# A change to a kernel

A Trainium2 kernel in Tile for eight cores. Each change is traced through the code before it is run; then its result is given, and at the end why.

## The reference

~~~python
import math
import jax, jax.numpy as jnp
from jax import lax
import numpy as np
D_MODEL = 1024
BATCH = 1
SEQ = 512
DEPTH = 1
HEAD_DIM = 64
N_HEADS_A = 8
N_HEADS_B = 8
WIDTH_A = N_HEADS_A * HEAD_DIM
WIDTH_B = N_HEADS_B * HEAD_DIM
ROPE_DIM = HEAD_DIM // 4
ROPE_THETA = 500000.0
IDX_HEADS = 8
IDX_DIM = 64
TOPK_MAX = 256
BLOCK_Q = 128
D_FF = 4 * D_MODEL
EPS = 1e-6
IN_SPLITS = (WIDTH_A, WIDTH_A, WIDTH_A,
             WIDTH_B, WIDTH_B, WIDTH_B,
             IDX_HEADS * IDX_DIM, IDX_DIM,
             IDX_HEADS,
             D_MODEL, D_MODEL)
IN_COLS = sum(IN_SPLITS)
kernel_name = "hybrid_dsa_stickbreaking_sqrelu_block"
def rmsnorm(x, g):
    x32 = x.astype(jnp.float32)
    y = x32 * lax.rsqrt(jnp.mean(x32 * x32, axis=-1, keepdims=True) + EPS)
    return (y * g.astype(jnp.float32)).astype(x.dtype)
def rope_tables(seq_len):
    pos = jnp.arange(seq_len, dtype=jnp.float32)
    inv_freq = ROPE_THETA ** (-jnp.arange(0, ROPE_DIM, 2, dtype=jnp.float32) / ROPE_DIM)
    ang = pos[:, None] * inv_freq[None, :]
    return jnp.cos(ang), jnp.sin(ang)
def partial_rope(x, cos, sin):
    half = ROPE_DIM // 2
    x1 = x[..., :half]
    x2 = x[..., half:ROPE_DIM]
    cos = cos.astype(x.dtype)
    sin = sin.astype(x.dtype)
    return jnp.concatenate([x1 * cos - x2 * sin, x2 * cos + x1 * sin, x[..., ROPE_DIM:]], axis=-1)
def to_blocks(a, nblk):
    return a.reshape((a.shape[0], nblk, BLOCK_Q) + a.shape[2:]).swapaxes(0, 1)
def from_blocks(a):
    a = a.swapaxes(0, 1)
    return a.reshape((a.shape[0], a.shape[1] * a.shape[2]) + a.shape[3:])
def token_mixers(q_a, k_a, v_a, q_b, k_b, v_b, q_i, k_i, w_i):
    L = q_a.shape[1]
    nblk = L // BLOCK_Q
    topk = min(TOPK_MAX, L // 4)
    f32 = jnp.float32
    key_pos = jnp.arange(L, dtype=jnp.int32)
    scale = HEAD_DIM ** -0.5
    idx_scale = (IDX_DIM ** -0.5) * (IDX_HEADS ** -0.5)
    def block_fn(args):
        qa, qi, wi, qb, t0 = args
        t = t0 + jnp.arange(BLOCK_Q, dtype=jnp.int32)
        rel = jax.nn.relu(jnp.einsum('bqhd,bsd->bqhs', qi, k_i).astype(f32))
        isc = jnp.einsum('bqhs,bqh->bqs', rel, wi.astype(f32)) * idx_scale
        causal = key_pos[None, :] <= t[:, None]
        isc = jnp.where(causal[None], isc, -jnp.inf)
        _, sel = lax.top_k(isc, topk)
        valid = sel <= t[None, :, None]
        kg = jax.vmap(lambda kb, ib: kb[ib])(k_a, sel)
        vg = jax.vmap(lambda vb, ib: vb[ib])(v_a, sel)
        logit = jnp.einsum('bqhd,bqkhd->bqhk', qa, kg).astype(f32) * scale
        logit = jnp.where(valid[:, :, None, :], logit, -jnp.inf)
        p = jax.nn.softmax(logit, axis=-1).astype(vg.dtype)
        oa = jnp.einsum('bqhk,bqkhd->bqhd', p, vg)
        z = jnp.einsum('bqhd,bshd->bhqs', qb, k_b).astype(f32) * scale
        strict = (key_pos[None, :] < t[:, None])[None, None]
        log_1mb = jnp.where(strict, jax.nn.log_sigmoid(-z), 0.0)
        after = lax.cumsum(log_1mb, axis=3, reverse=True) - log_1mb
        att = jnp.where(strict, jnp.exp(jax.nn.log_sigmoid(z) + after), 0.0)
        ob = jnp.einsum('bhqs,bshd->bqhd', att.astype(v_b.dtype), v_b)
        return oa, ob
    starts = jnp.arange(nblk, dtype=jnp.int32) * BLOCK_Q
    oa, ob = lax.map(block_fn, (to_blocks(q_a, nblk), to_blocks(q_i, nblk),
                                to_blocks(w_i, nblk), to_blocks(q_b, nblk), starts))
    return from_blocks(oa), from_blocks(ob)
def setup_float32(seed: int = 0) -> dict:
    key = jax.random.key(0)
    ks = jax.random.split(key, 16)
    f32 = jnp.float32
    nrm = lambda k, shape, fan_in: jax.random.normal(k, shape, f32) * (fan_in ** -0.5)
    gain = lambda k: 1.0 + 0.05 * jax.random.normal(k, (DEPTH, D_MODEL), f32)
    return {
        "x": jax.random.normal(ks[0], (BATCH, SEQ, D_MODEL), f32),
        "c": jax.random.normal(ks[1], (BATCH, D_MODEL), f32),
        "w_ada": nrm(ks[2], (DEPTH, D_MODEL, 6 * D_MODEL), D_MODEL),
        "b_ada": 0.01 * jax.random.normal(ks[3], (DEPTH, 6 * D_MODEL), f32),
        "g_pre_mix": gain(ks[4]),
        "w_in": nrm(ks[5], (DEPTH, D_MODEL, IN_COLS), D_MODEL),
        "w_up_a": nrm(ks[6], (DEPTH, WIDTH_A, D_MODEL), WIDTH_A),
        "w_up_b": nrm(ks[7], (DEPTH, WIDTH_B, D_MODEL), WIDTH_B),
        "w_out": nrm(ks[8], (DEPTH, D_MODEL, D_MODEL), D_MODEL),
        "g_post_mix": gain(ks[9]),
        "g_pre_ffn": gain(ks[10]),
        "w_ff1": nrm(ks[11], (DEPTH, D_MODEL, D_FF), D_MODEL),
        "w_ff2": nrm(ks[12], (DEPTH, D_FF, D_MODEL), D_FF),
        "g_post_ffn": gain(ks[13]),
    }
def reference_float32(x, c, w_ada, b_ada, g_pre_mix, w_in, w_up_a, w_up_b, w_out, g_post_mix,
              g_pre_ffn, w_ff1, w_ff2, g_post_ffn):
    B, L, D = x.shape
    cos, sin = rope_tables(L)
    cos_h, sin_h = cos[:, None, :], sin[:, None, :]
    split_at = list(np.cumsum(IN_SPLITS)[:-1])
    for l in range(DEPTH):
        mod = jax.nn.silu(c) @ w_ada[l] + b_ada[l]
        sh1, sc1, ga1, sh2, sc2, ga2 = [m[:, None, :] for m in jnp.split(mod, 6, axis=-1)]
        h = rmsnorm(x, g_pre_mix[l]) * (1.0 + sc1) + sh1
        proj = h @ w_in[l]
        qa, ka, va, qb, kb, vb, qi, ki, wi, gate_a, gate_b = jnp.split(proj, split_at, axis=-1)
        heads = lambda t, n: t.reshape(B, L, n, HEAD_DIM)
        qa = partial_rope(heads(qa, N_HEADS_A), cos_h, sin_h)
        ka = partial_rope(heads(ka, N_HEADS_A), cos_h, sin_h)
        va = heads(va, N_HEADS_A)
        qb, kb, vb = heads(qb, N_HEADS_B), heads(kb, N_HEADS_B), heads(vb, N_HEADS_B)
        qi = partial_rope(qi.reshape(B, L, IDX_HEADS, IDX_DIM), cos_h, sin_h)
        ki = partial_rope(ki, cos, sin)
        oa, ob = token_mixers(qa, ka, va, qb, kb, vb, qi, ki, wi)
        ya = oa.reshape(B, L, WIDTH_A) @ w_up_a[l]
        yb = ob.reshape(B, L, WIDTH_B) @ w_up_b[l]
        merged = jax.nn.sigmoid(gate_a) * ya + jax.nn.sigmoid(gate_b) * yb
        y = merged @ w_out[l]
        x = x + ga1 * rmsnorm(y, g_post_mix[l])
        h = rmsnorm(x, g_pre_ffn[l]) * (1.0 + sc2) + sh2
        u = jax.nn.relu(h @ w_ff1[l])
        y = (u * u) @ w_ff2[l]
        x = x + ga2 * rmsnorm(y, g_post_ffn[l])
    return x
_drawn_inputs = setup_float32
def setup_float32(seed=0):
    import zlib
    import numpy as np
    out = dict(_drawn_inputs(seed))
    spreads = {}
    factors = {'b_ada': 2.92}
    for name, (base, spread) in spreads.items():
        noise = np.random.default_rng([zlib.crc32(name.encode()), seed]).standard_normal(out[name].shape)
        drawn = base * np.exp(spread * noise) if base else spread * noise
        out[name] = __import__('jax').numpy.asarray(drawn.astype(out[name].dtype))
    for name, factor in factors.items():
        out[name] = (out[name] * factor).astype(out[name].dtype)
    return out
def setup_inputs():
    return {k: jnp.asarray(v).astype(jnp.bfloat16) for k, v in setup_float32(0).items()}
def reference(**inputs):
    out = reference_float32(**{k: v.astype(jnp.float32) for k, v in inputs.items()})
    return jax.tree.map(lambda v: v.astype(jnp.bfloat16), out)
~~~

## The kernel

This version passes the check below. Parts that the changes do not touch are left out, as marked.

~~~python
import numpy as np
import ml_dtypes
import concourse.bass as bass
import concourse.tile as tile
from concourse import mybir
AF = mybir.ActivationFunctionType
OP = mybir.AluOpType
AX = mybir.AxisListType
BF = mybir.dt.bfloat16
F32 = mybir.dt.float32
RG = [list(range(8))]
EPS = 1e-6
NEG = -1e30
bf16 = ml_dtypes.bfloat16
def input_shard_spec():
    R = ("core_a", "core_b", "hbm")
    return {
        "c": (None, R),
        "w_ada": (None, R, None),
        "w_ff1": (None, None, R),
        "w_ff2": (None, R, None),
    }
def _tables():
# ... lines 24 to 55 left out
    pack = np.concatenate([pack, perm], axis=1)
    return rot.astype(bf16), cs[0:80].astype(bf16), cm.astype(bf16), pack.astype(bf16), (p[:, None] % 32 == p[None, :] % 32).astype(np.float32)
def kernel(tc, ins, outs):
    nc = tc.nc
# ... lines 60 to 64 left out
    pack_d = nc.inline_tensor(pack_np, name="tbl_pack")
    dsum_d = nc.inline_tensor(dsum_np, name="tbl_dsum")
    x_d = ins["x"][0]
    win_d = ins["w_in"][0]
    ET = mybir.EngineType
    chain = []
    def dep(a, b, why):
        tc.add_manual_dep(
            a.ins, b.ins.name,
            mybir.DependencyInfo(mybir.DependencyClass.Sync, mybir.DependencyReason.DATA),
            reason=why,
        )
    def load(dst, src, after=None):
        i = nc.sync.dma_start(out=dst, in_=src)
        if after is not None:
            dep(i, after, "pace")
        if len(chain) >= 2:
            dep(i, chain[-2], "pace")
        chain.append(i)
        return i
    def coll(o, i, kind, pat):
        sem = cc.sems[len(used)]
        used.append(sem)
        n = cc.remote_dma_broadcast_einops(o, i, remote_sem=sem, **{kind: pat})
        cc.wait_inc(sem, n, acquire=[o])
    def kslices(src):
        return src.rearrange("(k p) c -> p k c", p=128)
    with tc.sbuf_pool(name="sb", bufs=1) as sb:
        cur_pool = [sb]
        def T(shape, dt, name, **kw):
            return cur_pool[0].tile(shape, dt, name=name, **kw)
        def M(shape, dt, name, **kw):
            return sb.tile(shape, dt, name=name, **kw)
# ... lines 98 to 100 left out
        pmg = sb.tile([128, 8, 16], F32, name="pmg")
        kkg = sb.tile([64, 8, 512], BF, name="kkg")
        qg = sb.tile([64, 8, 64], BF, name="qg")
        vag = sb.tile([128, 8, 4, 64], BF, name="vag")
        obg = sb.tile([64, 8, 64], BF, name="obg")
        gg = sb.tile([128, 8, 2, 64], BF, name="gg")
        pmbg = sb.tile([128, 8, 32], F32, name="pmbg")
        used = []
        cc_cm = tc.collective(replica_groups=RG, sems=7, shared_outs=[t[:] for t in (pmg, qg, kkg, vag, obg, gg, pmbg)])
        cc = cc_cm.__enter__()
        pid = nc.sync.partition_id()
        r64 = pid * 64
        pidv = nc.vector.partition_id()
        craw = M([128, 1], BF, "craw")
        nc.scalar.dma_start(out=craw[:], in_=ins["c"][0].rearrange("(p o) -> p o", o=1))
        xt = [sb1.tile([128, 1024], BF, name=f"xt{i}") for i in range(4)]
        wadaA = sb1.tile([128, 2048], BF, name="wadaA")
        pack = M([128, 9, 128], BF, "pack")
        nc.sync.dma_start(out=xt[0][:], in_=x_d[0:128, :])
        nc.scalar.dma_start(out=pack[:, 0:2, :], in_=pack_d[:, 0:256].rearrange("p (a c) -> p a c", a=2))
        nc.sync.dma_start(out=wadaA[:], in_=ins["w_ada"][0][:, 0:2048])
        for i in range(1, 4):
            nc.sync.dma_start(out=xt[i][:], in_=x_d[128 * i:128 * i + 128, :])
        ident, dd, d0, d1, ntri, nones, strict, bones, perm = (pack[:, i, :] for i in range(9))
        vecr = [M([64, 128], BF, f"vecr{i}") for i in range(2)]
        for v in vecr:
            nc.vector.memset(v[:], 0.0)
        b_ada = ins["b_ada"][0].rearrange("(a c) -> a c", c=128)
        nc.scalar.dma_start(out=vecr[0][0:48, :], in_=b_ada)
        for t, o_, nm in ((0, 48, "g_pre_mix"), (1, 0, "g_post_mix"), (1, 8, "g_pre_ffn"), (1, 16, "g_post_ffn")):
            (nc.gpsimd if t else nc.scalar).dma_start(out=vecr[t][o_:o_ + 8, :], in_=ins[nm][0].rearrange("(a c) -> a c", c=128))
        wq = M([128, 8, 584], BF, "wq")
        def load_wq(i, after=None):
            r = nc.sync.dma_start(out=wq[:, 2 * i:2 * i + 2, :], in_=kslices(win_d[256 * i:256 * i + 256, 3072:3656]))
            if after is not None:
                dep(r, after, "pace")
            return r
        load_wq(0)
        cs = M([80, 512], BF, "cs")
# ... lines 140 to 155 left out
        with tc.psum_pool(name="p1", bufs=1) as p1, tc.manual_schedule(engines={ET.PE, ET.Activation, ET.DVE}):
            pwarm = p1.tile([128, 512], F32, name="pwarm")
            def dummy(n):
                for _ in range(n):
                    nc.tensor.matmul(pwarm[:], warm[:, 0:128], warm[:], start=True, stop=True)
# ... lines 161 to 163 left out
            nc.scalar.activation(cden[:], craw[:], AF.Exp, scale=-1.0)
            nc.vector.tensor_scalar(cden[:], cden[:], 1.0, None, op0=OP.add)
            nc.vector.reciprocal(cden[:], cden[:])
            nc.vector.tensor_tensor(silu[:], craw[:], cden[:], op=OP.mult)
            rstd = M([128, 4], F32, "rstd")
            junk = sb1.tile([128, 1024], BF, name="junk")
            junk2 = sb1.tile([128, 1024], BF, name="junk2")
            xn = [sb1.tile([128, 1024], BF, name=f"xn{i}") for i in range(4)]
            tpb = [p1.tile([128, 2, 512], BF, name=f"tpb{i}") for i in range(4)]
            pmod = p1.tile([128, 16], F32, name="pmod")
            pvec = p1.tile([128, 128], BF, name="pvec")
            pm = M([128, 16], F32, "pm")
            def sumsq(i):
                if i != 2:
                    nc.scalar.activation(junk[:], xt[i][:], AF.Square, accum_out=ss[:, i:i + 1])
                else:
                    nc.vector.scalar_tensor_tensor(junk2[:], xt[i][:], 1.0, xt[i][:], op0=OP.mult, op1=OP.mult, accum_out=ss[:, i:i + 1])
            def norm(i):
                nc.scalar.activation(rstd[:, i:i + 1], ss[:, i:i + 1], AF.Ln, scale=1.0 / 1024, bias=eps[:])
                nc.scalar.activation(rstd[:, i:i + 1], rstd[:, i:i + 1], AF.Exp, scale=-0.5)
                nc.vector.tensor_scalar(xn[i][:], xt[i][:], rstd[:, i:i + 1], None, op0=OP.mult)
            def xpose(i):
                for d in range(8):
                    nc.tensor.transpose(tpb[d // 2][:, d % 2, 128 * i:128 * i + 128], xn[i][:, 128 * d:128 * d + 128], ident)
            def vecT(t):
                nc.tensor.transpose(pvec[:, 64 * t:64 * t + 64], vecr[t][:], ident[0:64, 0:64])
            def evac(eng, d, r=slice(0, 512)):
                src = tpb[d // 2][:, d % 2, r]
                if eng is nc.scalar:
                    eng.activation(hT[:, d, r], src, AF.Identity, scale=s1[:, d:d + 1], bias=modA[:, d:d + 1])
                else:
                    eng.tensor_scalar(hT[:, d, r], src, s1[:, d:d + 1], modA[:, d:d + 1], op0=OP.mult, op1=OP.add)
            dummy(7)
            sumsq(0)
            norm(0)
            for m in range(16):
                nc.tensor.matmul(pmod[:, m:m + 1], wadaA[:, 128 * m:128 * m + 128], silu[:], start=True, stop=True)
            pmc = nc.vector.tensor_copy(pm[:], pmod[:])
            coll(pmg[:], pm[:], "repeat", "R p f -> S p R f")
# ... lines 203 to 208 left out
            xpose(1)
            sumsq(3)
            nc.vector.tensor_copy(vecs[:, 0:64], pvec[:, 0:64])
            red = nc.vector.tensor_reduce(modA[:], pmg[:].rearrange("p r f -> p f r"), axis=AX.X, op=OP.add)
            nc.vector.tensor_tensor(modA[:], modA[:], vecs[:, 0:16], op=OP.add)
            nc.vector.scalar_tensor_tensor(s1[:], modA[:, 8:16], 1.0, vecs[:, 48:56], op0=OP.add, op1=OP.mult)
            norm(2)
            norm(3)
            xpose(2)
            xpose(3)
            vecT(1)
            dummy(2)
            for d in range(2):
                evac(nc.scalar, d, slice(0, 256))
            for d in range(2):
                evac(nc.scalar, d, slice(256, 512))
            for d in range(2, 4):
                evac(nc.scalar, d)
            for d in range(4, 8):
                evac(nc.vector, d)
            nc.vector.tensor_copy(vecs[:, 64:88], pvec[:, 64:88])
            nc.vector.tensor_copy(hTo[:, 0:4, :], hT[:, 0:4, bass.ds(pidv * 64, 64)])
            nc.vector.tensor_copy(hTo[:, 4:8, :], hT[:, 4:8, bass.ds(pidv * 64, 64)])
        sb1_cm.__exit__(None, None, None)
        load_wq(1, pmc)
        nc.sync.dma_start(out=cs[:], in_=cs_d[:, :])
        load_wq(2)
        chain.append(load_wq(3))
        nc.sync.dma_start(out=rot[:], in_=rot_d[:, :].rearrange("p (a c) -> p a c", a=2))
        nc.sync.dma_start(out=pack[:, 2:9, :], in_=pack_d[:, 256:1152].rearrange("p (a c) -> p a c", a=7))
        for h in range(2):
            nc.sync.dma_start(out=cm[64 * h:64 * h + 64, :], in_=cm_d[bass.ds(r64, 64), 256 * h:256 * h + 256])
        wqkb = M([128, 8, 128], BF, "wqkb")
        load(wqkb[:, :, 0:64], kslices(win_d[:, bass.ds(r64 + 1536, 64)]))
        load(wqkb[:, :, 64:128], kslices(win_d[:, bass.ds(r64 + 2048, 64)]))
        load(wka[:, :, 0:64], kslices(win_d[:, bass.ds(r64, 64)]))
        load(wka[:, :, 64:128], kslices(win_d[:, bass.ds(r64 + 512, 64)]))
        wvv = M([128, 8, 128], BF, "wvv")
        load(wvv[:, :, 0:64], kslices(win_d[:, bass.ds(r64 + 1024, 64)]))
        load(wvv[:, :, 64:128], kslices(win_d[:, bass.ds(r64 + 2560, 64)]))
        wga = M([128, 8, 128], BF, "wga")
        load(wga[:], kslices(win_d[:, bass.ds(pid * 128 + 3656, 128)]))
        wgb = M([128, 8, 128], BF, "wgb")
        load(wgb[:], kslices(win_d[:, bass.ds(pid * 128 + 4680, 128)]))
        wadaB = M([128, 4096], BF, "wadaB")
        for i in range(2):
            load(wadaB[:, 2048 * i:2048 * i + 2048], ins["w_ada"][0][:, 2048 + 2048 * i:4096 + 2048 * i])
        xr = M([128, 2, 256], BF, "xr")
        for j in range(4):
            nc.sync.dma_start(out=xr[32 * j:32 * j + 32, :, :], in_=x_d[bass.ds(r64, 64), 256 * j:256 * j + 256].rearrange("(a r) c -> r a c", a=2))
        wupb = M([128, 4, 1024], BF, "wupb")
        for i in range(2):
            load(wupb[:, 2 * i:2 * i + 2, :], kslices(ins["w_up_b"][0][256 * i:256 * i + 256, :]))
        nc.sync.dma_start(out=dsum[:], in_=dsum_d[:, :])
        wupa = M([128, 4, 1024], BF, "wupa")
        for i in range(2):
            load(wupa[:, 2 * i:2 * i + 2, :], kslices(ins["w_up_a"][0][256 * i:256 * i + 256, :]))
        wout = M([128, 8, 1024], BF, "wout")
        wf1 = M([128, 8, 512], BF, "wf1")
        wf2 = M([128, 4, 1024], BF, "wf2")
        load(wout[:, 0:2, :], kslices(ins["w_out"][0][0:256, :]))
        sb2_cm = tc.sbuf_pool(name="sb2", bufs=1, reuse_waits="tile")
        cur_pool[0] = sb2_cm.__enter__()
        p2_cm = tc.psum_pool(name="p2", bufs=1, reuse_waits="tile")
        p2 = p2_cm.__enter__()
        def bank(tag, bufs, dt=F32):
            return p2.tile([128, 512 if dt == F32 else 1024], dt, name="bank" + tag + ("b" if dt == BF else ""), tag=tag, bufs=bufs)
        W_ = lambda dt=F32: bank("w", 3, dt)
        Z_ = lambda: bank("z", 4)
        A_ = lambda: bank("a", 1)
        ms = tc.manual_schedule(engines={ET.PE, ET.Activation, ET.DVE, ET.Pool, ET.SP})
        ms.__enter__()
        KO = (4, 0, 1, 5, 6, 2, 7, 3)
        def proj(dst, w, ks=KO):
            for k in ks:
                nc.tensor.matmul(dst, w[:, k, :], hT[:, k, :], start=(k == KO[0]), stop=(k == KO[7]))
        for a in range(4):
            k = slice(2 * a, 2 * a + 2)
            nc.gpsimd.tensor_copy(wki[:, k, 0:64], wq[:, k, 512:576])
            nc.gpsimd.tensor_copy(wki[:, k, 64:72], wq[:, k, 520:528])
# ... lines 289 to 301 left out
        pk2 = A_()
        nc.tensor.matmul(pk2[:], dd[0:80, :], kk0[:], start=True, stop=True)
        kki = T([128, 512], BF, "kki")
        nc.scalar.copy(kki[:], pk2[:])
        pw = W_()
        for n, k in enumerate(KO):
            for e in range(2):
                nc.tensor.matmul(pw[64 * e:64 * e + 64, 0:8], hTo[:, k, :], wq[:, k, 576:584], start=(n == 0), stop=(n == 7), skip_group_check=True)
        wsc = T([128, 8], F32, "wsc")
        nc.scalar.copy(wsc[:], pw[:, 0:8])
        pq2 = Z_()
        for e in range(2):
            nc.tensor.matmul(pq2[:, 0:256], perm if e else ident, qr[:, e, :, :].rearrange("p t r -> p (t r)"), start=(e == 0), stop=(e == 1))
        qqi = T([128, 4, 64], BF, "qqi")
        nc.scalar.copy(qqi[:].rearrange("p t r -> p (t r)"), pq2[:, 0:256])
        dgw = T([128, 4, 128], BF, "dgw")
        for i, h in enumerate((1, 3, 4, 6)):
# ... lines 319 to 346 left out
        SA = T([128, 256], F32, "SA")
        SB = T([128, 256], F32, "SB")
        L = T([128, 128], F32, "L")
        cur, nxt = S0, SA
        Lsw = T([128, 128], F32, "Lsw")
        def swap(i, h):
            if i >= 0:
                nc.vector.tensor_copy(Lsw[64 * h:64 * h + 64, 8 * i:8 * i + 8], L[64 - 64 * h:128 - 64 * h, 8 * i:8 * i + 8])
# ... lines 355 to 378 left out
        for j in range(3, -1, -1):
            W = 512 - 128 * j
# ... lines 381 to 384 left out
        for j in range(4):
            W = 512 - 128 * j
# ... lines 387 to 389 left out
        def sp_abs(j):
            nc.scalar.activation(zc[j][:], pz[j][:, 0:512 - 128 * j], AF.Abs)
        def sp_relu(j):
            nc.scalar.activation(zs[j][:], pz[j][:, 0:512 - 128 * j], AF.Relu)
        def sp_exp(j):
            nc.scalar.activation(zc[j][:], zc[j][:], AF.Exp, scale=-1.0)
        def sp_ln(j):
            nc.scalar.activation(zc[j][:], zc[j][:], AF.Ln, bias=1.0)
            nc.gpsimd.tensor_tensor(sp[j][:], zc[j][:], zs[j][:], op=OP.add)
# ... lines 399 to 427 left out
        def gate_act(g):
            nc.scalar.activation(eg[:, g, :], pg[g][:], AF.Exp, scale=-1.0)
            nc.scalar.activation(eg[:, g, :], eg[:, g, :], AF.Ln, bias=1.0)
            nc.scalar.activation(sg[:, g, :], eg[:, g, :], AF.Exp, scale=-1.0)
        pg = [W_(), None]
        proj(pg[0][:], wga, KO[0:4])
        pka2 = A_()
        nc.tensor.matmul(pka2[:], ident, kr[:, 0, :], start=True, stop=False)
        nc.tensor.matmul(pka2[:], perm, kr[:, 1, :], start=False, stop=True)
        proj(pg[0][:], wga, KO[4:8])
        pvw = pvv[:].rearrange("p (t c) -> p t c", t=4)
        nc.scalar.copy(va[:], pvw[:, :, 0:64])
        nc.scalar.copy(vb[:], pvw[:, :, 64:128])
        sp_ln(0)
        kka = T([64, 512], BF, "kka")
        qqa = T([64, 512], BF, "qqa")
        nc.scalar.activation(qqa[:], pka2[0:64, :], AF.Copy, scale=0.125)
        nc.scalar.copy(kka[:], pka2[64:128, :])
        coll(qg[:], qqa[:].rearrange("p (s f) -> p s f", s=8), "rearrange", "R p S f -> S p R f")
        coll(kkg[:], kka[:], "repeat", "R p f -> S p R f")
# ... lines 448 to 451 left out
        for j in range(3, -1, -1):
            W = 512 - 128 * j
            nc.tensor.matmul(pz[j][:, 0:W], ntri, sp[j][:], start=False, stop=(j == 3), skip_group_check=True)
            for jj in range(j + 1, 4):
                o_ = 128 * (jj - j)
                nc.tensor.matmul(pz[j][:, o_:W], nones, sp[jj][:], start=False, stop=(jj == 3), skip_group_check=True)
            att[j] = T([128, W], BF, f"att{j}")
            nc.scalar.activation(att[j][:], pz[j][:, 0:W], AF.Exp)
        nc.scalar.activation(eg[:, 1, :], pg[1][:], AF.Exp, scale=-1.0)
        pmB = W_()
        for m in range(32):
            nc.tensor.matmul(pmB[:, m:m + 1], wadaB[:, 128 * m:128 * m + 128], silu[:], start=True, stop=True)
        pmb = T([128, 32], F32, "pmb")
        pob = A_()
        for j in range(4):
            nc.tensor.matmul(pob[0:64, 128 * j:512], vb[:, j, :], att[j][:], start=(j == 0), stop=(j == 3), skip_group_check=True)
        nc.scalar.activation(eg[:, 1, :], eg[:, 1, :], AF.Ln, bias=1.0)
        ob = T([64, 512], BF, "ob")
        obc = nc.scalar.copy(ob[:], pob[0:64, :])
        for i in range(1, 4):
            load(wout[:, 2 * i:2 * i + 2, :], kslices(ins["w_out"][0][256 * i:256 * i + 256, :]), obc if i == 1 else None)
        for i in range(2):
            load(wf1[:, 4 * i:4 * i + 4, :], kslices(ins["w_ff1"][0][512 * i:512 * i + 512, :]))
        for i in range(2):
            load(wf2[:, 2 * i:2 * i + 2, :], kslices(ins["w_ff2"][0][256 * i:256 * i + 256, :]))
        nc.scalar.copy(pmb[:], pmB[:, 0:32])
        nc.scalar.activation(sg[:, 1, :], eg[:, 1, :], AF.Exp, scale=-1.0)
        st = [M([128, 4], F32, f"st{a}") for a in range(2)]
        jka = M([128, 256], BF, "jka")
        jkd = M([128, 256], BF, "jkd")
        for a in range(2):
            nc.scalar.activation(jka[:], xr[:, a, :], AF.Square, accum_out=st[a][:, 3:4])
        coll(obg[:], ob[:].rearrange("p (s f) -> p s f", s=8), "rearrange", "R p S f -> S p R f")
        coll(pmbg[:], pmb[:], "repeat", "R p f -> S p R f")
        coll(gg[:], sg[:], "rearrange", "R p g (S f) -> S p R g f")
        oT = M([128, 4, 64], BF, "oT")
        tb = M([128, 8, 64], BF, "tb")
        pl = []
        for t in range(4):
            p_ = Z_()
            for e in range(2):
                nc.tensor.matmul(p_[64 * e:64 * e + 64, :], qg[:, 2 * t + e, :], kkg[:, 2 * t + e, :], start=True, stop=False, skip_group_check=True)
            pl.append(p_)
        pdm = W_()
        nc.tensor.matmul(pdm[:], warm[:, 0:128], warm[:], start=True, stop=True)
        for t in range(4):
            nc.tensor.matmul(pl[t][:, 0:256], d0, mb[:], start=False, stop=False, skip_group_check=True)
            nc.tensor.matmul(pl[t][:, 256:512], d1, mb[:], start=False, stop=True, skip_group_check=True)
        nmx, p, pT = ([None] * 4 for _ in range(3))
        sm = T([128, 4], F32, "sm")
        def soft(t):
            nmx[t] = T([128, 1], F32, f"nmx{t}")
            nc.vector.tensor_reduce(nmx[t][:], pl[t][:], axis=AX.X, op=OP.max, negate=True)
            p[t] = T([128, 512], BF, f"p{t}")
            nc.scalar.activation(p[t][:], pl[t][:], AF.Exp, bias=nmx[t][:], accum_out=sm[:, t:t + 1])
        def back(t):
            ptp = W_(BF) if t < 3 else bank("a", 1, BF)
            for kt in range(4):
                nc.tensor.transpose(ptp[:, 128 * kt:128 * kt + 128], p[t][:, 128 * kt:128 * kt + 128], ident)
            return ptp
        def pv_evac(t, ptp):
            pT[t] = T([128, 4, 128], BF, f"pT{t}")
            if t == 3:
                nc.scalar.copy(pT[t][:].rearrange("p a b -> p (a b)"), ptp[:, 0:512])
            else:
                nc.vector.tensor_copy(pT[t][:].rearrange("p a b -> p (a b)"), ptp[:, 0:512])
        def pv_mm(t, po):
            for e in range(2):
                for kt in range(4):
                    nc.tensor.matmul(po[64 * e:64 * e + 64, 64 * t:64 * t + 64], vag[:, 2 * t + e, kt, :], pT[t][:, kt, 64 * e:64 * e + 64], start=(kt == 0), stop=(kt == 3), skip_group_check=True)
        soft(0)
        soft(1)
        soft(2)
        soft(3)
        ob2 = T([128, 4, 64], BF, "ob2")
        obv = obg[:].rearrange("p (t e) r -> p t e r", e=2)
        for e in range(2):
            nc.gpsimd.tensor_copy(ob2[64 * e:64 * e + 64, :, :], obv[:, :, e, :])
        modB = M([128, 32], F32, "modB")
        r4 = T([128, 4, 32], F32, "r4")
        nc.gpsimd.tensor_tensor(r4[:], pmbg[:, 0:4, :], pmbg[:, 4:8, :], op=OP.add)
        nc.gpsimd.tensor_tensor(r4[:, 0:2, :], r4[:, 0:2, :], r4[:, 2:4, :], op=OP.add)
        nc.gpsimd.tensor_tensor(modB[:], r4[:, 0, :], r4[:, 1, :], op=OP.add)
        nc.gpsimd.tensor_tensor(modB[:], modB[:], vecs[:, 16:48], op=OP.add)
        s2 = M([128, 8], F32, "s2")
        nc.gpsimd.tensor_scalar(s2[:], modB[:, 16:24], 1.0, None, op0=OP.add)
        nc.gpsimd.tensor_tensor(s2[:], s2[:], vecs[:, 72:80], op=OP.mult)
        sh2 = M([128, 8], BF, "sh2")
        nc.gpsimd.tensor_copy(sh2[:], modB[:, 8:16])
        gcol = M([128, 16], BF, "gcol")
        nc.gpsimd.tensor_tensor(gcol[:, 0:8], modB[:, 0:8], vecs[:, 64:72], op=OP.mult)
        nc.gpsimd.tensor_tensor(gcol[:, 8:16], modB[:, 24:32], vecs[:, 80:88], op=OP.mult)
        pyb = Z_()
        def yb(cts):
            for ct in cts:
                for t in range(4):
                    nc.tensor.matmul(pyb[:, 64 * ct:64 * ct + 64], wupb[:, t, 128 * ct:128 * ct + 128], ob2[:, t, :], start=(t == 0), stop=(t == 3))
        bk = [back(0), back(1)]
        yb(range(4))
        bk.append(back(2))
        bk.append(back(3))
        yb(range(4, 8))
        for t in range(3):
            pv_evac(t, bk[t])
        pv_evac(3, bk[3])
        nc.vector.reciprocal(sm[:], sm[:])
        rX = T([128, 4, 64], BF, "rX")
        nc.vector.tensor_tensor(rX[:], dd[:, 0:64].unsqueeze(1).to_broadcast([128, 4, 64]), sm[:].unsqueeze(2).to_broadcast([128, 4, 64]), op=OP.mult)
        pR = W_()
        for t in range(4):
            nc.tensor.matmul(pR[:, 64 * t:64 * t + 64], bones, rX[:, t, :], start=True, stop=True)
        rS = T([128, 256], F32, "rS")
        nc.scalar.copy(rS[:], pR[:, 0:256])
        po = Z_()
        for t in range(4):
            pv_mm(t, po)
        nc.vector.tensor_tensor(oT[:].rearrange("p a b -> p (a b)"), po[:, 0:256], rS[:], op=OP.mult)
        nc.vector.tensor_tensor(tb[:], pyb[:].rearrange("p (c r) -> p c r", c=8), gg[:, :, 1, :], op=OP.mult)
        pya = [Z_() for _ in range(2)]
        mT = M([128, 8, 64], BF, "mT")
        for q in range(2):
            for c in range(4):
                ct = 4 * q + c
                for t in range(4):
                    nc.tensor.matmul(pya[q][:, 64 * c:64 * c + 64], wupa[:, t, 128 * ct:128 * ct + 128], oT[:, t, :], start=(t == 0), stop=(t == 3))
        pgm = W_()
        for q in range(2):
            for j in range(4):
                for g in range(2):
                    gc = 8 * q + 2 * j + g
                    nc.tensor.matmul(pgm[32 * j:32 * j + 32, 256 * q + 128 * g:256 * q + 128 * g + 128], gcol[:, gc:gc + 1].to_broadcast([128, 32]), ident, start=True, stop=True, skip_group_check=True, tile_position=(0, 32 * j))
        G = M([128, 2, 256], F32, "G")
        nc.scalar.copy(G[:].rearrange("p q c -> p (q c)"), pgm[:])
        ta = M([128, 8, 64], BF, "ta")
        for q in range(2):
            nc.vector.tensor_tensor(ta[:, 4 * q:4 * q + 4, :], pya[q][:, 0:256].rearrange("p (c r) -> p c r", c=4), gg[:, 4 * q:4 * q + 4, 0, :], op=OP.mult)
            nc.vector.tensor_tensor(mT[:, 4 * q:4 * q + 4, :], ta[:, 4 * q:4 * q + 4, :], tb[:, 4 * q:4 * q + 4, :], op=OP.add)
        ms.__exit__(None, None, None)
        p2_cm.__exit__(None, None, None)
# ... lines 591 to 605 left out
        H = range(2)
        y = [bank("y", 2) for _ in H]
        ps = bank("s", 1)
        pt = [bank("t", 2, BF) for _ in H]
        cf = [T([128, 3], F32, f"cf{a}") for a in H]
        rs = [T([128, 8], F32, f"rs{a}") for a in H]
        yG = [T([128, 256], F32, f"yG{a}") for a in H]
        x1 = [T([128, 256], F32, f"x1{a}") for a in H]
        hn = [T([128, 256], BF, f"hn{a}") for a in H]
        h2 = [T([128, 8, 32], BF, f"h2{a}") for a in H]
        for a in H:
            for k in range(8):
                for j in range(4):
                    nc.tensor.matmul(y[a][32 * j:32 * j + 32, 0:256], mT[:, k, 32 * a:32 * a + 32], wout[:, k, 256 * j:256 * j + 256], start=(k == 0), stop=(k == 7), skip_group_check=True, tile_position=(0, 32 * j))
        def rstd(dst, src):
            nc.scalar.activation(dst, src, AF.Ln, scale=1.0 / 1024, bias=eps[:])
            nc.scalar.activation(dst, dst, AF.Exp, scale=-0.5)
        def act_sq(a):
            nc.scalar.activation(jka[:], y[a][:, 0:256], AF.Square, accum_out=st[a][:, 0:1])
            nc.scalar.activation(jka[:], yG[a][:], AF.Square, accum_out=st[a][:, 1:2])
        def stats(a):
            nc.tensor.matmul(ps[:, 4 * a:4 * a + 4], dsum[:], st[a][:], start=True, stop=True, skip_group_check=True)
        def gain1(a):
            nc.vector.tensor_tensor(yG[a][:], y[a][:, 0:256], G[:, 0, :], op=OP.mult)
        def cross(a):
            nc.vector.scalar_tensor_tensor(jkd[:], yG[a][:], 2.0, xr[:, a, :], op0=OP.mult, op1=OP.mult, accum_out=st[a][:, 2:3])
        def quad(a):
            nc.vector.scalar_tensor_tensor(rs[a][:, 2:3], cf[a][:, 0:1], rs[a][:, 0:1], cf[a][:, 1:2], op0=OP.mult, op1=OP.add)
            nc.vector.scalar_tensor_tensor(rs[a][:, 3:4], rs[a][:, 2:3], rs[a][:, 0:1], cf[a][:, 2:3], op0=OP.mult, op1=OP.add)
        def resid(a):
            nc.vector.scalar_tensor_tensor(x1[a][:], yG[a][:], rs[a][:, 0:1], xr[:, a, :], op0=OP.mult, op1=OP.add)
        def norm2(a):
            nc.vector.tensor_scalar(hn[a][:], x1[a][:], rs[a][:, 1:2], None, op0=OP.mult)
            for g in H:
                nc.tensor.transpose(pt[g][:, 128 * a:128 * a + 128], hn[a][:, 128 * g:128 * g + 128], ident)
        pd = bank("u", 3)
        def warmup(n):
            for _ in range(n):
                nc.tensor.matmul(pd[:], warm[:, 0:128], warm[:], start=True, stop=True)
        def send_h2(a):
            hv = h2[a][:].rearrange("p (j g) f -> p g j f", g=2)
            nc.vector.tensor_copy(hv[:, 0], pt[0][:, 128 * a:128 * a + 128].rearrange("p (j f) -> p j f", j=4))
            nc.scalar.copy(hv[:, 1], pt[1][:, 128 * a:128 * a + 128].rearrange("p (j f) -> p j f", j=4))
            coll(hg[a][:], h2[a][:], "repeat", "R p t f -> S p R t f")
        wf1s = T([128, 8, 512], BF, "wf1s")
        def wscale(eng, k):
            if eng is nc.scalar:
                eng.activation(wf1s[:, k, :], wf1[:, k, :], AF.Copy, scale=s2[:, k:k + 1])
            else:
                eng.tensor_scalar(wf1s[:, k, :], wf1[:, k, :], s2[:, k:k + 1], None, op0=OP.mult)
        for k in range(2):
            wscale(nc.gpsimd, k)
        pb = bank("u", 3)
        b1 = T([128, 4], F32, "b1")
        gain1(0)
        cross(0)
        act_sq(0)
        stats(0)
        gain1(1)
        rstd(rs[0][:, 0:1], ps[:, 0:1])
        nc.vector.tensor_copy(cf[0][:], ps[:, 1:4])
        act_sq(1)
        quad(0)
        cross(1)
        stats(1)
        rstd(rs[0][:, 1:2], rs[0][:, 3:4])
        resid(0)
        norm2(0)
        for c in range(4):
            for k in range(8):
                nc.tensor.matmul(pb[:, c:c + 1], wf1[:, k, 128 * c:128 * c + 128], sh2[:, k:k + 1], start=(k == 0), stop=(k == 7))
        warmup(3)
        rstd(rs[1][:, 0:1], ps[:, 4:5])
        nc.vector.tensor_copy(cf[1][:], ps[:, 5:8])
        quad(1)
        send_h2(0)
        rstd(rs[1][:, 1:2], rs[1][:, 3:4])
        resid(1)
        norm2(1)
        send_h2(1)
        nc.scalar.copy(b1[:], pb[:, 0:4])
        wscale(nc.vector, 2)
        wscale(nc.scalar, 3)
        wscale(nc.scalar, 4)
        wscale(nc.vector, 5)
        wscale(nc.vector, 6)
        wscale(nc.vector, 7)
        warmup(3)
        u2 = [T([128, 4, 256], BF, f"u2{a}") for a in H]
        ur = T([128, 4, 256], BF, "ur")
        zs = [[T([128, 8, 4, 32], BF, f"zs{a}{g}") for g in H] for a in H]
        zsl = T([128, 8, 2, 32], BF, "zsl")
        def ff1(a, cp):
            pu = bank("u", 3)
            for ci in H:
                c = 2 * cp + ci
                for k in range(8):
                    nc.tensor.matmul(pu[:, 256 * ci:256 * ci + 256], wf1s[:, k, 128 * c:128 * c + 128], hg[a][:, :, k, :], start=(k == 0), stop=(k == 7))
            for ci in H:
                nc.scalar.activation(ur[:, 2 * cp + ci, :], pu[:, 256 * ci:256 * ci + 256], AF.Relu, bias=b1[:, 2 * cp + ci:2 * cp + ci + 1])
            nc.vector.tensor_tensor(u2[a][:, 2 * cp:2 * cp + 2, :], ur[:, 2 * cp:2 * cp + 2, :], ur[:, 2 * cp:2 * cp + 2, :], op=OP.mult)
        def ff2(a, g, jp):
            last = a == 1 and g == 1
            o_ = (zsl if last and jp else zs[a][g][:, :, 2 * jp:2 * jp + 2, :])[:].rearrange("p s j f -> p j s f")
            pz_ = bank("u", 3)
            for ji in H:
# ... lines 712 to 714 left out
                for c in range(4):
                    nc.tensor.matmul(pz_[:, 256 * ji:256 * ji + 256], wf2[:, c, 128 * dt:128 * dt + 128], u2[a][:, c, :], start=(c == 0), stop=(c == 3))
                if last and jp:
                    f = nc.scalar.copy if ji else nc.vector.tensor_copy
                    f(o_[:, ji], pz_[:, 256 * ji:256 * ji + 256].rearrange("p (s f) -> p s f", s=8))
            if last and jp:
                coll(zl[:].rearrange("p r t f -> p r (t f)"), zsl[:].rearrange("p s t f -> p s (t f)"), "rearrange", "R p S f -> S p R f")
                return
            (nc.scalar.copy if jp else nc.vector.tensor_copy)(o_, pz_[:].rearrange("p (j s f) -> p j s f", j=2, s=8))
            if last:
                coll(zr[a][g][:, :, 0:2, :].rearrange("p r t f -> p r (t f)"), zs[a][g][:, :, 0:2, :].rearrange("p s t f -> p s (t f)"), "rearrange", "R p S f -> S p R f")
# ... lines 726 to 729 left out
        def reduce_rows(a, g):
            for r in range(8):
                nc.tensor.matmul(pf[a][:, 128 * g:128 * g + 128], zr[a][g][:, r, :, :].rearrange("p t f -> p (t f)"), ident, start=(r == 0), stop=(r == 7))
        def reduce_part(jp):
            src = zl if jp else zr[1][1][:, :, 0:2, :]
            for r in range(8):
                nc.tensor.matmul(pf[1][64 * jp:64 * jp + 64, 128:256], src[:, r, :, :].rearrange("p t f -> p (t f)"), ident, start=(r == 0), stop=(r == 7), skip_group_check=True)
        pG = [T([128, 256], F32, f"pG{a}") for a in H]
        ob16 = [T([128, 256], BF, f"ob16{a}") for a in H]
        def final1(a):
            nc.scalar.activation(jka[:], pf[a][:, 0:256], AF.Square, accum_out=rs[a][:, 4:5])
        def final2(a):
            nc.tensor.matmul(psf[:, a:a + 1], dsum[:], rs[a][:, 4:5], start=True, stop=True, skip_group_check=True)
            nc.vector.tensor_tensor(pG[a][:], pf[a][:, 0:256], G[:, 1, :], op=OP.mult)
            rstd(rs[a][:, 5:6], psf[:, a:a + 1])
            nc.vector.scalar_tensor_tensor(ob16[a][:], pG[a][:], rs[a][:, 5:6], x1[a][:], op0=OP.mult, op1=OP.add)
            for h in H:
                coll(og[a][64 * h:64 * h + 64], ob16[a][64 * h:64 * h + 64, :], "repeat", "R p f -> S p R f")
# ... lines 748 to 777 left out
~~~

## The check

Each version is built for the chip and then run in the instruction-level simulator with its race detector on. The run must end, and the outputs must be finite and agree with the reference within bounds. A version can fail by a data race, a semaphore race, a deadlock, NaN or inf, wrong values, a read of memory that it has not written, or a refusal by the build. The simulator fills memory that was never written with NaN and refuses most reads of bytes that still belong to an earlier tile. Tile gives a tile its slot at its first write; tiles of one tag take their slots in the order in which the code first writes them, while other ready work may be reordered; a deadlock over slots is found when the kernel is built.

## Change 1, to the kernel above

~~~diff
--- before.py
+++ after.py
@@ -74,12 +74,13 @@
             mybir.DependencyInfo(mybir.DependencyClass.Sync, mybir.DependencyReason.DATA),
             reason=why,
         )
+    depth = [4]
     def load(dst, src, after=None):
         i = nc.sync.dma_start(out=dst, in_=src)
         if after is not None:
             dep(i, after, "pace")
-        if len(chain) >= 2:
-            dep(i, chain[-2], "pace")
+        if len(chain) >= depth[0]:
+            dep(i, chain[-depth[0]], "pace")
         chain.append(i)
         return i
     def coll(o, i, kind, pat):
@@ -218,13 +219,9 @@
             xpose(3)
             vecT(1)
             dummy(2)
-            for d in range(2):
-                evac(nc.scalar, d, slice(0, 256))
-            for d in range(2):
-                evac(nc.scalar, d, slice(256, 512))
-            for d in range(2, 4):
+            for d in (0, 1, 2):
                 evac(nc.scalar, d)
-            for d in range(4, 8):
+            for d in (4, 5, 6, 7, 3):
                 evac(nc.vector, d)
             nc.vector.tensor_copy(vecs[:, 64:88], pvec[:, 64:88])
             nc.vector.tensor_copy(hTo[:, 0:4, :], hT[:, 0:4, bass.ds(pidv * 64, 64)])
@@ -251,6 +248,7 @@
         wgb = M([128, 8, 128], BF, "wgb")
         load(wgb[:], kslices(win_d[:, bass.ds(pid * 128 + 4680, 128)]))
         wadaB = M([128, 4096], BF, "wadaB")
+        depth[0] = 2
         for i in range(2):
             load(wadaB[:, 2048 * i:2048 * i + 2048], ins["w_ada"][0][:, 2048 + 2048 * i:4096 + 2048 * i])
         xr = M([128, 2, 256], BF, "xr")
@@ -266,7 +264,6 @@
         wout = M([128, 8, 1024], BF, "wout")
         wf1 = M([128, 8, 512], BF, "wf1")
         wf2 = M([128, 4, 1024], BF, "wf2")
-        load(wout[:, 0:2, :], kslices(ins["w_out"][0][0:256, :]))
         sb2_cm = tc.sbuf_pool(name="sb2", bufs=1, reuse_waits="tile")
         cur_pool[0] = sb2_cm.__enter__()
         p2_cm = tc.psum_pool(name="p2", bufs=1, reuse_waits="tile")
@@ -468,12 +465,11 @@
         nc.scalar.activation(eg[:, 1, :], eg[:, 1, :], AF.Ln, bias=1.0)
         ob = T([64, 512], BF, "ob")
         obc = nc.scalar.copy(ob[:], pob[0:64, :])
-        for i in range(1, 4):
-            load(wout[:, 2 * i:2 * i + 2, :], kslices(ins["w_out"][0][256 * i:256 * i + 256, :]), obc if i == 1 else None)
+        for i in range(4):
+            load(wout[:, 2 * i:2 * i + 2, :], kslices(ins["w_out"][0][256 * i:256 * i + 256, :]), obc if i == 0 else None)
         for i in range(2):
             load(wf1[:, 4 * i:4 * i + 4, :], kslices(ins["w_ff1"][0][512 * i:512 * i + 512, :]))
-        for i in range(2):
-            load(wf2[:, 2 * i:2 * i + 2, :], kslices(ins["w_ff2"][0][256 * i:256 * i + 256, :]))
+        load(wf2[:, 0:2, :], kslices(ins["w_ff2"][0][0:256, :]))
         nc.scalar.copy(pmb[:], pmB[:, 0:32])
         nc.scalar.activation(sg[:, 1, :], eg[:, 1, :], AF.Exp, scale=-1.0)
         st = [M([128, 4], F32, f"st{a}") for a in range(2)]
@@ -511,10 +507,7 @@
             return ptp
         def pv_evac(t, ptp):
             pT[t] = T([128, 4, 128], BF, f"pT{t}")
-            if t == 3:
-                nc.scalar.copy(pT[t][:].rearrange("p a b -> p (a b)"), ptp[:, 0:512])
-            else:
-                nc.vector.tensor_copy(pT[t][:].rearrange("p a b -> p (a b)"), ptp[:, 0:512])
+            (nc.scalar.copy if t == 2 else nc.vector.tensor_copy)(pT[t][:].rearrange("p a b -> p (a b)"), ptp[:, 0:512])
         def pv_mm(t, po):
             for e in range(2):
                 for kt in range(4):
@@ -550,13 +543,12 @@
         yb(range(4))
         bk.append(back(2))
         bk.append(back(3))
-        yb(range(4, 8))
         for t in range(3):
             pv_evac(t, bk[t])
-        pv_evac(3, bk[3])
         nc.vector.reciprocal(sm[:], sm[:])
         rX = T([128, 4, 64], BF, "rX")
         nc.vector.tensor_tensor(rX[:], dd[:, 0:64].unsqueeze(1).to_broadcast([128, 4, 64]), sm[:].unsqueeze(2).to_broadcast([128, 4, 64]), op=OP.mult)
+        pv_evac(3, bk[3])
         pR = W_()
         for t in range(4):
             nc.tensor.matmul(pR[:, 64 * t:64 * t + 64], bones, rX[:, t, :], start=True, stop=True)
@@ -565,6 +557,7 @@
         po = Z_()
         for t in range(4):
             pv_mm(t, po)
+        yb(range(4, 8))
         nc.vector.tensor_tensor(oT[:].rearrange("p a b -> p (a b)"), po[:, 0:256], rS[:], op=OP.mult)
         nc.vector.tensor_tensor(tb[:], pyb[:].rearrange("p (c r) -> p c r", c=8), gg[:, :, 1, :], op=OP.mult)
         pya = [Z_() for _ in range(2)]
@@ -644,9 +637,10 @@
                 nc.tensor.matmul(pd[:], warm[:, 0:128], warm[:], start=True, stop=True)
         def send_h2(a):
             hv = h2[a][:].rearrange("p (j g) f -> p g j f", g=2)
-            nc.vector.tensor_copy(hv[:, 0], pt[0][:, 128 * a:128 * a + 128].rearrange("p (j f) -> p j f", j=4))
+            c_ = nc.vector.tensor_copy(hv[:, 0], pt[0][:, 128 * a:128 * a + 128].rearrange("p (j f) -> p j f", j=4))
             nc.scalar.copy(hv[:, 1], pt[1][:, 128 * a:128 * a + 128].rearrange("p (j f) -> p j f", j=4))
             coll(hg[a][:], h2[a][:], "repeat", "R p t f -> S p R t f")
+            return c_
         wf1s = T([128, 8, 512], BF, "wf1s")
         def wscale(eng, k):
             if eng is nc.scalar:
@@ -657,40 +651,48 @@
             wscale(nc.gpsimd, k)
         pb = bank("u", 3)
         b1 = T([128, 4], F32, "b1")
+        def b1mm(ks):
+            for c in range(4):
+                for k in ks:
+                    nc.tensor.matmul(pb[:, ks[0] + c:ks[0] + c + 1], wf1[:, k, 128 * c:128 * c + 128], sh2[:, k:k + 1], start=(k == ks[0]), stop=(k == ks[-1]))
         gain1(0)
         cross(0)
         act_sq(0)
+        warmup(1)
         stats(0)
         gain1(1)
+        cross(1)
         rstd(rs[0][:, 0:1], ps[:, 0:1])
         nc.vector.tensor_copy(cf[0][:], ps[:, 1:4])
-        act_sq(1)
+        nc.scalar.activation(jka[:], y[1][:, 0:256], AF.Square, accum_out=st[1][:, 0:1])
         quad(0)
-        cross(1)
-        stats(1)
         rstd(rs[0][:, 1:2], rs[0][:, 3:4])
+        nc.scalar.activation(jka[:], yG[1][:], AF.Square, accum_out=st[1][:, 1:2])
+        b1mm(range(0, 4))
         resid(0)
         norm2(0)
-        for c in range(4):
-            for k in range(8):
-                nc.tensor.matmul(pb[:, c:c + 1], wf1[:, k, 128 * c:128 * c + 128], sh2[:, k:k + 1], start=(k == 0), stop=(k == 7))
-        warmup(3)
+        stats(1)
+        send_h2(0)
+        warmup(5)
         rstd(rs[1][:, 0:1], ps[:, 4:5])
         nc.vector.tensor_copy(cf[1][:], ps[:, 5:8])
         quad(1)
-        send_h2(0)
         rstd(rs[1][:, 1:2], rs[1][:, 3:4])
         resid(1)
         norm2(1)
-        send_h2(1)
-        nc.scalar.copy(b1[:], pb[:, 0:4])
+        b1mm(range(4, 8))
+        warmup(2)
+        h2c = send_h2(1)
+        dep(nc.sync.dma_start(out=wf2[:, 2:4, :], in_=kslices(ins["w_ff2"][0][256:512, :])), h2c, "pace")
+        b1p = T([128, 8], F32, "b1p")
+        nc.vector.tensor_copy(b1p[:], pb[:, 0:8])
+        nc.vector.tensor_tensor(b1[:], b1p[:, 0:4], b1p[:, 4:8], op=OP.add)
         wscale(nc.vector, 2)
         wscale(nc.scalar, 3)
         wscale(nc.scalar, 4)
         wscale(nc.vector, 5)
         wscale(nc.vector, 6)
         wscale(nc.vector, 7)
-        warmup(3)
         u2 = [T([128, 4, 256], BF, f"u2{a}") for a in H]
         ur = T([128, 4, 256], BF, "ur")
         zs = [[T([128, 8, 4, 32], BF, f"zs{a}{g}") for g in H] for a in H]
~~~

### Trace

1. Hunks, in order.
- `load`: pacing distance becomes `depth[0]`, 4 and then 2 from `wadaB` on.
- `evac`: ACT takes d=0,1,2; DVE takes 4,5,6,7,3. Touches `tpb[0..3]` and `hT`.
- The first `wout` load moves behind `obc`; `wf2[:, 2:4, :]` moves to after `send_h2(1)`.
- `pv_evac`: t=2 on ACT, the rest on DVE; t=3 follows `rX`.
- `yb(range(4, 8))` moves behind `pv_mm`, on `pyb`.
- `send_h2` returns its DVE copy.
- `b1mm` splits k into halves, in `pb` columns 0..7; new `b1p` [128,8] F32.
- `cross(1)`, the two Squares of row half 1, `stats(1)`, `send_h2(0)` and the warmups are reordered; `pd` is now written before `pb` in tag "u".

2. Pacing. `chain` starts with one entry, `load_wq(3)`. The `wqkb` loads find lengths 1 and 2 and the first `wka` load finds 3, so none has an edge. The second `wka` load finds 4 and waits on `chain[-4]`, the `load_wq(3)` entry. The two `wadaB` loads use `chain[-2]`. Every edge points backward, so no cycle forms. Does any reader rely on pacing for its data? Each destination is a tracked tile and the matmuls reading it get their own edge from the DMA; "pace" edges only thin the traffic.

3. `evac`. `tpb[i]` is 2*512*2 = 2048 bytes, one bank. ACT reads d=2 and DVE reads d=3, both in `tpb[1]`. The Trainium skill's PSUM page says that two engines reading one bank and quadrant together collide, reads included. Is this pair ordered? Both reads name the same tile, and Tile serializes a same-bank pair of two engines within one tensor: DVE's d=3, traced after `evac(nc.scalar, 2)`, waits for it. DVE does 4..7 first, in banks `tpb[2]` and `tpb[3]`, where ACT does nothing. ACT never waits on DVE's d=3 here, so no cycle. All eight slices of `hT` are written: {0,1,2} and {4,5,6,7,3}. `hTo` copies come afterwards on DVE and depend on ACT's slices through the tile `hT`.

4. `wout`. The loop is now `range(4)`, rows 0, 256, 512, 768, filling all of `wout[:, 0:8, :]`, with `obc` on i=0. Later loads reach it through `chain[-2]` only partly: i=1 waits on an earlier `wupa` load, which affects time alone. `obc` needs `pob`, hence `vb` and `att`, none of which needs `wout`. Its first write now falls after `sb2` is opened, but it stays a tile of `sb`, and its reader `y[a]` is much later.

5. `wf2`. Rows 0..255 go into k-slices 0..1 early; rows 256..511 into 2..3 late. Who reads slices 2..3? The matmul in `ff2`, `wf2[:, c, ...]` for c up to 3, traced after the DMA, so the tile's RAW edge covers it. `dep(..., h2c, "pace")` waits on the DVE copy inside `send_h2(1)`. That copy needs `pt[0]` from PE, thus `norm2(1)`; nothing there reads slices 2..3. `c_` is an instruction handle of the same kind as `pmc`. `ff2` is partly left out, but the printed matmul shows the indices.

6. Attention slots. Tag "w" has three slots, in first-write order ... `pmB`, `pdm`, `bk0`, `bk1`, `bk2`, `pR`, `pgm`. At `pR` the holders are the three `bk` tiles. A slot frees with `pv_evac(0)` on DVE, which precedes `reciprocal` and `rX`, the very input of `pR`. Could `pv_evac(2)` on ACT be stuck? It needs only `back(2)`, earlier on PE, and precedes `rS` on ACT. `pv_evac(3)` now sits behind `rX` on DVE; `pv_mm(3)` waits for it after `pR`. DVE waits on nothing from `pR` before that point. The order runs through.

7. `yb`. Tag "z": `pl[0..3]` hold four slots; `pyb`, `po`, then two `pya` are first written in that order, as before. `pyb` now lives longer, yet `po` needs only `pl[1]`'s slot, freed by `soft(1)`. `pya` takes those of `pl[2]`, `pl[3]`. Does `start=True` for ct=4 spoil ct=0..3? By the skill's PSUM page, it clears bits across the bank, not data, and those groups are finished. `tb` reads `pyb` after ct=7; PE does `yb(range(4, 8))` before `pya`, which needs `oT`, and `oT` needs only `po` and `rS`. No cycle.

8. `st` and `stats(1)`. Writers of `st[1]`: column 3 the early `xr` Square, column 2 `cross(1)`, columns 0 and 1 the two separate Squares. All precede `stats(1)`. `yG[1]` is written by `gain1(1)` before `cross(1)`. `ps[:, 4:8]` is written after the `ps[:, 0:4]` readers and Tile orders that bank. ACT's `rstd(rs[0][:, 1:2], ...)` waits for `quad(0)`, which waits for `cf[0]` and the first `rstd`, both resting on `stats(0)` alone.

9. `pt`. `send_h2(0)` empties columns 0..127 before `norm2(1)` transposes into 128..255 of the same banks. ACT's copy now precedes `rstd(rs[1]...)`, which awaits `stats(1)`. PE order is `b1mm(range(0, 4))`, transposes 0, `stats(1)`, `warmup(5)`, transposes 1: each input arrives from earlier work. The `hg[0]`, `hg[1]` collectives keep their order.

10. `b1mm`. First trip, k=0..3: columns 0+c = 0..3, start at 0, stop at 3. Second, k=4..7: columns 4..7, start at 4, stop at 7. Groups run one after another, so clearing never hits an open sum. `b1p[:]` copies all eight written columns, F32 from PSUM on DVE; `b1` adds 0:4 and 4:8, restoring the sum over eight k. Both additions' operands are SBUF. `ff1` reads `b1` afterwards on ACT. `b1p` is 32 bytes per partition.

11. Tag "u", three slots. `pd` takes the first at `warmup(1)`, `pb` the second, the first `pu` the third. The next `pu` needs `pd` or `pb` to be released: `pd`'s last printed write is `warmup(2)`, and `pb`'s reader is the `b1p` copy, both before `ff1`. Whether unseen tail lines call `warmup` again is not shown; a long-held `pd` would occupy one of three slots under either order.

12. Weighing. No printed line yields a fault. The riskiest new access is the ACT/DVE sharing of `tpb[1]`, closed by `tpb` being one tracked tile with `evac(nc.scalar, d)` traced ahead of `evac(nc.vector, d)`. The slot order of tag "u" is the residual doubt. The forecast is that the version will pass.

Verdict before the run: it passes the check (chance of passing: 86 in 100).

### Result

The version passed the check.

## Why change 1 passed

A near version gave wrong values:

~~~text
AssertionError: relative error 1.653847e-01 > 2e-2
assert 0.16538468625781264 < 0.02
~~~

From that version to this one (the hunks that bear on the fault; 8 others are left out):

~~~diff
--- before.py
+++ after.py
@@ -653,5 +655,5 @@
             for c in range(4):
                 for k in ks:
-                    nc.tensor.matmul(pb[:, c:c + 1], wf1[:, k, 128 * c:128 * c + 128], sh2[:, k:k + 1], start=(k == 0), stop=(k == 7), skip_group_check=True)
+                    nc.tensor.matmul(pb[:, ks[0] + c:ks[0] + c + 1], wf1[:, k, 128 * c:128 * c + 128], sh2[:, k:k + 1], start=(k == ks[0]), stop=(k == ks[-1]))
         gain1(0)
         cross(0)
@@ -680,7 +682,10 @@
         norm2(1)
         b1mm(range(4, 8))
-        warmup(4)
-        send_h2(1)
-        nc.scalar.copy(b1[:], pb[:, 0:4])
+        warmup(2)
+        h2c = send_h2(1)
+        dep(nc.sync.dma_start(out=wf2[:, 2:4, :], in_=kslices(ins["w_ff2"][0][256:512, :])), h2c, "pace")
+        b1p = T([128, 8], F32, "b1p")
+        nc.vector.tensor_copy(b1p[:], pb[:, 0:8])
+        nc.vector.tensor_tensor(b1[:], b1p[:, 0:4], b1p[:, 4:8], op=OP.add)
         wscale(nc.vector, 2)
         wscale(nc.scalar, 3)
~~~

The place most easily broken is `b1mm`, which splits the eight-k sum into `range(0, 4)` and `range(4, 8)`. What keeps it right is the write to `pb[:, ks[0] + c:ks[0] + c + 1]` with `start=(k == ks[0])`. Each half then has its own four columns and its own start, every group ends before the next begins, and `b1p[:, 0:4]` plus `b1p[:, 4:8]` restores the sum.

The near version wrote both halves to `pb[:, c:c + 1]`, with `start=(k == 0)`, `stop=(k == 7)` and `skip_group_check=True`. The deciding rule is on the Trainium skill's PSUM page: a start matmul clears the written-bits of the whole 2 KiB bank over the quadrants it writes, not only its own columns. The starts of c=1, 2 and 3 therefore cleared the bits of the columns before them. After the first half only column 3 still had its bit. At k=4, columns 0 to 2 were overwritten and lost k=0..3; column 3 added correctly. The bias `b1` was thus finite but wrong in three of four columns, which fits `relative error 1.653847e-01 > 2e-2`. The message does not name `pb`, but of the differing lines printed here only these change the arithmetic. By that page the chip would go wrong too (not run).

The trace in hindsight. Step 10 decides it: "Groups run one after another, so clearing never hits an open sum" holds, since columns 0..3 are finished at k=3 before columns 4..7 start. Recounted, `b1p` is 8 * 4 = 32 bytes per partition, and the pacing, bank and slot counts of steps 2, 3, 6 and 7 also stand. Step 12 ranked the ACT and DVE sharing of `tpb[1]` as the riskiest access; the near version's run shows the split sum in `pb` to be the place that broke. Step 5 rested partly on left-out lines of `ff2`, and step 11 left open a later use of `pd`. The pass settles both doubts for the build and the simulator.

To carry over. When an accumulation over several columns of one PSUM bank is split into passes, check whether a start for one column falls between the first and last matmul of another column. If it does, and it writes the same quadrants, the earlier partial sum is overwritten when its second pass begins.
